# A change to a kernel

A Trainium2 kernel in raw Bass. Each change is traced through the code before it is run; then its result is given, and at the end why.

## The inputs

From the reference program:

~~~python
D_MODEL = 1024
BATCH = 1
SEQ = 1024
DEPTH = 1
DEC_BATCH = 8
DEC_SEQ = 1
PAST_LEN = 4096
PAGE_SIZE = 128
SWA_CONFIGS = ((128, 1), (512, 4), (2048, 16))
N_SWA_GROUPS = 3
SWA_HEADS = 8
SWA_HEAD_DIM = 64
SWA_WIDTH = N_SWA_GROUPS * SWA_HEADS * SWA_HEAD_DIM
SWA_OUT = SWA_HEADS * SWA_HEAD_DIM
SWA_BLOCK = 128
DN_HEADS = 8
DN_DK = 128
DN_DV = 128
DN_CONV = 4
DN_CONV_DIM = DN_HEADS * (2 * DN_DK + DN_DV)
DN_CHUNK = 64
N_EXPERT_GROUPS = 4
EXPERTS_PER_GROUP = 8
N_EXPERTS = N_EXPERT_GROUPS * EXPERTS_PER_GROUP
TOP_K_IN_GROUP = 2
D_EXPERT = 512
MOE_BLOCK = 128
EPS = 1e-6
IN_SIZES = (SWA_WIDTH, SWA_WIDTH, SWA_WIDTH, DN_CONV_DIM, DN_HEADS, DN_HEADS, DN_HEADS * DN_DV, D_MODEL, D_MODEL)
IN_WIDTH = 3 * SWA_WIDTH + DN_CONV_DIM + 2 * DN_HEADS + DN_HEADS * DN_DV + 2 * D_MODEL
kernel_name = "dilated_swa_gdn_hmoe_step"
~~~

The reference program's inputs, by name, type and shape:

~~~text
x_prompt: float32 [1, 1024, 1024]
x_sample: float32 [8, 1, 1024]
cache_swa0_kv: float32 [1, 8, 128, 2, 8, 64]
cache_swa1_kv: float32 [1, 8, 512, 2, 8, 64]
cache_swa2_kv: float32 [1, 8, 2048, 2, 8, 64]
state_dn_conv: float32 [1, 8, 3, 3072]
state_dn_S: float32 [1, 8, 8, 128, 128]
ln1_g: float32 [1, 1024]
w_in: float32 [1, 1024, 10768]
q_norm_g: float32 [1, 3, 64]
k_norm_g: float32 [1, 3, 64]
dn_conv_w: float32 [1, 4, 3072]
dn_a_log: float32 [1, 8]
dn_dt_bias: float32 [1, 8]
dn_norm_g: float32 [1, 128]
w_out_a: float32 [1, 512, 1024]
w_out_b: float32 [1, 1024, 1024]
w_o: float32 [1, 1024, 1024]
ln2_g: float32 [1, 1024]
w_rg: float32 [1, 1024, 4]
b_rg: float32 [1, 4]
w_re: float32 [1, 1024, 32]
b_re: float32 [1, 32]
w_e_gate: float32 [1, 32, 1024, 512]
w_e_up: float32 [1, 32, 1024, 512]
w_e_down: float32 [1, 32, 512, 1024]
~~~

## The kernel

This version passes the check below. Parts that the changes do not touch are left out, as marked.

~~~python
from contextlib import ExitStack
import concourse.bass as bass
from concourse import mybir
F32 = mybir.dt.float32
BF16 = mybir.dt.bfloat16
I32 = mybir.dt.int32
U32 = mybir.dt.uint32
ALU = mybir.AluOpType
ACT = mybir.ActivationFunctionType
AX = mybir.AxisListType
P = 128
D = 1024
KD = D // P
SEQ = 1024
NB = 8
TOK = SEQ + NB
NT = SEQ // P
# ... lines 18 to 21 left out
DNH, DK = 8, 128
# ... lines 23 to 30 left out
NE, NGE, EPG = 32, 4, 8
MAXH = 32
# ... lines 33 to 71 left out
SLOTS_S = (3, 4)
# ... lines 73 to 77 left out
    before = [j for j in range(n) if SLOTS[j] == SLOTS[n]]
# ... lines 79 to 105 left out
def build_constants(nc, m, pool):
    step = Chain(pool, m.pool_step)
    nc.gpsimd.iota(m.odd, pattern=[[1, P]], base=0, channel_multiplier=1).then_inc(m.iota_ready, 1)
    for ap, value in ((m.ident, 0.0), (m.ones, 1.0), (m.minus_half, -0.5)):
        step(nc.gpsimd.memset(ap, value))
    step(nc.gpsimd.affine_select(out=m.ident, in_=m.ident, compare_op=ALU.not_equal, fill=1.0, base=0,
                                 pattern=[[-1, P]], channel_multiplier=1))
    step(nc.gpsimd.tensor_copy(m.ident_b, m.ident))
def mark_odd(nc, m, dve):
    dve.wait_ge(m.iota_ready, 1)
    step = Chain(dve, m.parity_ready)
# ... lines 117 to 124 left out
def build_masks(nc, m, pool):
    step = Chain(pool, m.mask_step)
    step(nc.gpsimd.memset(m.mask_band, 0.0))
    yield
    step(nc.gpsimd.affine_select(out=m.triu, in_=m.ones, compare_op=ALU.is_ge, fill=0.0, base=0,
                                 pattern=[[1, P]], channel_multiplier=-1))
    yield
    step(nc.gpsimd.affine_select(out=m.mask_band[:, 0:P], in_=m.mask_band[:, 0:P],
                                 compare_op=ALU.is_ge, fill=NEG, base=0,
                                 pattern=[[1, P]], channel_multiplier=-1))
    yield
    step(nc.gpsimd.affine_select(out=m.mask_band[:, P:2 * P], in_=m.mask_band[:, P:2 * P],
                                 compare_op=ALU.is_ge, fill=NEG, base=0,
                                 pattern=[[-1, P]], channel_multiplier=1))
# ... lines 139 to 144 left out
    step(nc.gpsimd.affine_select(out=m.scratch_mask[:, 0:P], in_=m.scratch_mask[:, 0:P],
                                 compare_op=ALU.is_ge, fill=NEG, base=0,
                                 pattern=[[1, P]], channel_multiplier=-1))
# ... lines 148 to 151 left out
    step(nc.gpsimd.tensor_scalar(m.qk_gain[:, 0], m.qk_gain[:, 0], float(E) ** -0.5, None, ALU.mult))
def stage_norm1(nc, m):
    tiles = [(t, P) for t in range(NT)] + [(NT, NB)]
    XB = 4
    with ExitStack() as ctx:
# ... lines 157 to 162 left out
        squares_summed, rstd_ready, normed, turned, written, rstd_step = (
            semaphore(nc, m, f"n1_{x}") for x in
            ("squares_summed", "rstd_ready", "normed", "turned", "written", "rstd_step"))
        with nc.Block() as block:
# ... lines 167 to 179 left out
            def _(act):
                others = [i for i in range(len(m.small_loads)) if i != LN1]
                for t, n in tiles:
                    act.wait_ge(x_landed[t % XB], 16 * (t // XB + 1))
                    if t >= 2:
                        act.wait_ge(rstd_ready, t - 1)
                    if t >= 1:
                        act.wait_ge(squares_summed, t)
                    nc.scalar.activation(junk[0:n, :], xs[0:n, t % XB, :], ACT.Square,
                                         accum_out=ssq[0:n, t % 2, 0:1]).then_inc(squares_summed, 1)
# ... lines 190 to 192 left out
            def _(pool):
                build_constants(nc, m, pool)
                masks = build_masks(nc, m, pool)
                for t, n in tiles:
                    s = ssq[0:n, t % 2, :]
                    pool.wait_ge(squares_summed, t + 1)
# ... lines 199 to 202 left out
                    nc.gpsimd.tensor_tensor(s[:, 2:3], s[:, 1:2], m.minus_half[0:n, 0:1], ALU.pow).then_inc(rstd_ready, 1)
# ... lines 204 to 208 left out
            def _(dve):
                mark_odd(nc, m, dve)
                for t, n in tiles + [(NT + 1, 0)]:
                    if t == 1:
                        dve.wait_ge(m.ln1_landed, 16)
                    if t <= NT:
                        dve.wait_ge(rstd_ready, t + 1)
# ... lines 216 to 225 left out
            def _(pe):
                pe.wait_ge(m.pool_step, 5)
                for t, n in tiles:
# ... lines 229 to 231 left out
                    for k in range(KD):
                        last = nc.tensor.transpose(hps[:, t % 2, k, 0:n], hs[0:n, t % 2, k::KD], m.ident[0:n, 0:n])
                    last.then_inc(turned, 1)
def stage_attention(nc, m):
# ... lines 236 to 238 left out
    def rows(t):
# ... lines 240 to 244 left out
    with ExitStack() as ctx:
        def sb(name, shape, dt=F32):
            return ctx.enter_context(nc.sbuf_tensor("at_" + name, shape, dt))[:]
# ... lines 248 to 273 left out
        S = semaphores(nc, m, "at", "q_projected k_projected v_projected q_squared k_squared q_summed k_summed "
# ... lines 275 to 299 left out
        with nc.Block() as block:
# ... lines 301 to 368 left out
            def _(pe):
# ... lines 370 to 404 left out
                def turn_sample_scores(g):
                    pe.wait_ge(R["scored"], 8 * (g + 1))
                    pe.wait_ge(R["score_step"], 3 * (g + 1))
                    nc.tensor.transpose(pq[0:NB * NH, 0:P], d_score.rearrange("p b h -> p (b h)"), m.ident)
                    nc.tensor.matmul(pq[0:NB * NH, P:P + 1], d_diag.rearrange("p b h -> p (b h)"), m.ones[0:NB, 0:1],
                                     start=True, stop=True).then_inc(R["turned"], 1)
                def return_sample_probs(g):
                    pe.wait_ge(R["cols_ready"], g + 1)
                    nc.tensor.transpose(pq[:, 0:NB * NH], d_prob[:, 0:P], m.ident[0:NB * NH, 0:NB * NH])
# ... lines 414 to 435 left out
                def scores(a, hp):
                    g, t = prompt[a]
                    first = P * (not has_prev(g, t))
                    if 4 * a + hp >= 2:
                        pe.wait_ge(S["masked"], 4 * a + hp - 1)
                    for blk in range(first // P, 2):
# ... lines 442 to 446 left out
                def turn_probs(a, hp):
# ... lines 448 to 451 left out
                    for h in range(2):
                        for blk in range(not has_prev(g, t), 2):
                            c = h * 2 * P + blk * P
                            mm = nc.tensor.transpose(tps[:, c:c + P], prob[:, hp % 2, h, blk * P:(blk + 1) * P],
                                                     m.ident)
# ... lines 457 to 473 left out
                def turn_k(n):
# ... lines 475 to 478 left out
                    for hp in range(4):
                        mm = nc.tensor.transpose(tk[:, hp * P:(hp + 1) * P],
                                                 kv[:, a % 3, 0, hp * P:(hp + 1) * P], m.ident)
                    mm.then_inc(S["k_turned"], 1)
                def turn_q(n):
                    pe.wait_ge(S["q_scaled"], n + 1)
                    for hp in range(4):
                        mm = nc.tensor.transpose(tq[:, hp * P:(hp + 1) * P], sq[:, 0, hp * P:(hp + 1) * P], m.ident)
# ... lines 487 to 524 left out
            def _(dve):
                def mask_and_max(a, hp):
# ... lines 527 to 532 left out
                    first = P * (not has_prev(g, t))
                    mask = m.mask_pair if g == 2 else m.mask_band[:, first:2 * P]
                    nc.vector.tensor_tensor(prob[:, hp % 2, :, first:2 * P], sps[:, hp % 2, :, first:2 * P],
                                            bcast(mask.unsqueeze(1), [P, 2, 2 * P - first]), ALU.add
                                            ).then_inc(S["masked"], 1)
                    dve.wait_ge(S["masked"], 4 * a + hp + 1)
                    nc.vector.tensor_reduce(orow[:, a % 2, HW + 2 * hp:HW + 2 * hp + 2], prob[:, hp % 2, :, first:2 * P],
                                            AX.X, ALU.max, negate=True).then_inc(S["max_ready"], 1)
                def copy_pT(a, hp):
                    g, t = prompt[a]
                    first = P * (not has_prev(g, t))
# ... lines 544 to 546 left out
                    nc.vector.tensor_copy(pT[:, hp % 2, :, first:2 * P],
                                          tps.rearrange("p (h k) -> p h k", h=2)[:, :, first:2 * P]
# ... lines 549 to 551 left out
                def set_choices():
# ... lines 553 to 556 left out
                    nc.vector.tensor_reduce(of_b, m.ident[0:n, 0:n].rearrange("p (b h) -> p b h", b=NB), AX.X, ALU.add
                                            ).then_inc(R["set"], 1)
                    nc.vector.tensor_reduce(of_h, m.ident[0:n, 0:n].rearrange("p (b h) -> p h b", b=NB), AX.X, ALU.add
                                            ).then_inc(R["set"], 1)
                    nc.vector.tensor_reduce(own_head, m.ident.rearrange("p (j c) -> p c j", j=4)[:, 0:NH, :], AX.X, ALU.add
                                            ).then_inc(R["set"], 1)
                    dve.wait_ge(R["set"], 5)
                    for u in range(2):
                        nc.vector.tensor_reduce(own_row[:, u, 4 * u:4 * u + 4],
                                                m.ident.rearrange("p (j c) -> p j c", j=4), AX.X, ALU.add
# ... lines 567 to 576 left out
                def score_new(g):
# ... lines 578 to 583 left out
                    nc.vector.tensor_tensor(d_diag, bcast(m.ident[0:NB, 0:NB].unsqueeze(2), [NB, NB, NH]),
# ... lines 585 to 633 left out
                def scale(n, which, bank):
                    t, w = jobs[n][1], "qk".index(which)
                    r = rows(t)
# ... lines 637 to 678 left out
            def _(act):
# ... lines 680 to 694 left out
                def exps(a, hp):
                    g, t = prompt[a]
                    first = P * (not has_prev(g, t))
                    act.wait_ge(S["max_ready"], 4 * a + hp + 1)
                    for h in range(2):
                        c = 2 * hp + h
                        nc.scalar.activation(prob[:, hp % 2, h, first:2 * P],
                                             prob[:, hp % 2, h, first:2 * P], ACT.Exp,
# ... lines 703 to 705 left out
                for att, nxt in steps:
# ... lines 707 to 720 left out
                    if nxt:
# ... lines 722 to 725 left out
                        nc.scalar.activation(kv_rows(n, 1)[0:rows(t), :], pv[banded(t, 2), :], ACT.Copy
                                             ).then_inc(S["v_copied"], 1)
                    if att:
                        act.wait_ge(S["heads_done"], 4 * a + 4)
                        nc.scalar.activation(orow[:, a % 2, 0:HW], po[:, :], ACT.Copy).then_inc(S["o_ready"], 1)
            @block.gpsimd
            def _(pool):
                for n, (g, t) in enumerate(jobs):
                    r = rows(t)
                    for which in "kq":
# ... lines 736 to 751 left out
                        nc.gpsimd.tensor_tensor(dst[0:r, :].rearrange("p (h e) -> p h e", h=NH),
                                                sq[0:r, w, :].rearrange("p (h e) -> p h e", h=NH),
                                                bcast(m.qk_gain[0:r, w, g, :].unsqueeze(1), [r, NH, E]),
                                                ALU.mult).then_inc(S[which + "_normed"], 1)
                pool.wait_ge(S["o_ready"], len(prompt))
def stage_deltanet(nc, m):
    G3, C3 = 3, TOK // 3
    NC = NT
    with ExitStack() as ctx:
        def sb(name, shape, dt=F32):
            return ctx.enter_context(nc.sbuf_tensor("dn_" + name, shape, dt))[:]
        work, at = m.ring[:, 0:3, :].rearrange("p a b -> p (a b)"), [0]
        def carve(n):
            at[0] += n
            return work[:, at[0] - n:at[0]]
# ... lines 767 to 788 left out
        S_ = sb("S", [P, 2, P])
# ... lines 790 to 807 left out
        S = semaphores(nc, m, "dn", "ba_done gates_stepped dve_step g_ready gc_done act_gates gates_ready projected "
# ... lines 809 to 812 left out
                       "ds_done S_ready o_added o_squared o_summed o_rstd o_scaled o_turned oT_ready "
# ... lines 814 to 825 left out
        with nc.Block() as block:
            @block.sync
            def _(sp):
# ... lines 829 to 833 left out
                for h in range(DNH):
# ... lines 835 to 842 left out
                    if h >= 1:
                        sp.wait_ge(S["S_ready"], NC * h)
                        sp.dma_start(m.p_S[h - 1], S_[:, (h - 1) % 2, :]).then_inc(S_stored[(h - 1) % 2], 16)
                sp.wait_ge(S["S_ready"], NC * DNH)
# ... lines 847 to 850 left out
            def _(pe):
# ... lines 852 to 860 left out
                def turn_ba():
                    pe.wait_ge(S["ba_kept"], 4)
                    for i in range(2):
                        nc.tensor.transpose(x[1][:, i, :], baT[:, i * P:(i + 1) * P], m.ident)
                    nc.tensor.transpose(x[1][0:NB, 2, 0:16], baT[0:16, 2 * P:2 * P + NB], m.ident[0:16, 0:16]
                                        ).then_inc(S["ba_turned"], 1)
                def turn_conv():
                    pe.wait_ge(S["rows_landed"], 32)
                    for cw in range(24):
                        mm = nc.tensor.transpose(conv_ps[cw // 16][:, cw % 16, 0:28], conv_rows[:, cw * P:(cw + 1) * P],
                                                 m.ident[0:28, 0:28])
# ... lines 872 to 961 left out
                def turn_keys_values(h, i):
# ... lines 963 to 966 left out
                    elif h:
                        pe.wait_ge(S["S_ready"], NC * h)
                    for c in range(4):
                        mm = nc.tensor.transpose(side_bank[u][:, c, :], own(src, 4 * u + c), m.ident)
# ... lines 971 to 978 left out
                def turn_o(h, u):
# ... lines 980 to 982 left out
                    for c in range(4):
                        mm = nc.tensor.transpose(side_bank[u][:, c, :], o_all[:, 4 * u + c, :], m.ident)
# ... lines 985 to 1040 left out
                def recur(h, c, point):
                    q, k = (cm[:, h % 2, w, c * P:(c + 1) * P] for w in range(2))
                    n = NC * h + c
                    state = S_[:, h % 2, :]
                    if point == 0:
                        if c:
                            pe.wait_ge(S["S_ready"], n)
# ... lines 1048 to 1053 left out
                        nc.tensor.matmul(ks_ps, k, state, start=True, stop=True).then_inc(S["ks_done"], 1)
# ... lines 1055 to 1058 left out
                        nc.tensor.matmul(qs_ps, q, state, start=True, stop=True).then_inc(S["qs_done"], 1)
# ... lines 1060 to 1085 left out
            def _(act):
# ... lines 1087 to 1099 left out
                def evacuate(h, part, j):
# ... lines 1101 to 1105 left out
                    else:
# ... lines 1107 to 1111 left out
                        ins = nc.scalar.activation(raw[:, 3 + j * C3:3 + (j + 1) * C3], bank, ACT.Copy)
# ... lines 1113 to 1117 left out
                def square(h, part):
# ... lines 1119 to 1124 left out
                    at = slice(0, TOK) if part == "q" else slice(SEQ, TOK)
                    nc.scalar.activation(sqs[:, at], cm[:, h % 2, WPOS[part], at], ACT.Square).then_inc(S["squared"], 1)
# ... lines 1127 to 1134 left out
                def first_T(h):
                    for u in range(2):
                        act.wait_ge(S["turned_T"], 2 * h + u + 1)
                        nc.scalar.activation(half(T, u), xq[u], ACT.Copy).then_inc(S["T_ready"], 1)
                def levels(h):
                    for lev in range(6):
                        for u in range(2):
# ... lines 1142 to 1147 left out
                            nc.scalar.activation(half(M, u)[own], xq[u][own], ACT.Copy).then_inc(S["M_copied"], 1)
# ... lines 1149 to 1153 left out
                def recur(h, c, point):
                    n = NC * h + c
                    if point == 0:
# ... lines 1157 to 1159 left out
                        nc.scalar.activation(qs, qs_ps, ACT.Copy, scale=egc[:, c, h:h + 1]
                                             ).then_inc(S["qs_scaled"], 1)
                    elif point == 1:
# ... lines 1163 to 1165 left out
                        nc.scalar.activation(vn, v_ps, ACT.Copy, scale=weight[:, h % 2, c:c + 1]
# ... lines 1167 to 1209 left out
            def _(dve):
# ... lines 1211 to 1286 left out
                def weigh(h, u):
# ... lines 1288 to 1292 left out
                    step(nc.vector.tensor_tensor(half(U_, u), x[2], bcast(m.ident.unsqueeze(1), [P, 4, P]), ALU.mult))
# ... lines 1294 to 1307 left out
                def first_Tt(h, u):
                    first = half(Ttb, u)
# ... lines 1310 to 1314 left out
                    step(nc.vector.tensor_tensor(first, half(Uc, u), bcast(blocks[:, 0, :].unsqueeze(1), [P, 4, 64]),
                                                 ALU.mult))
                    nc.vector.tensor_tensor(first, bcast(blocks[:, 6, :].unsqueeze(1), [P, 4, 64]), first, ALU.subtract
# ... lines 1318 to 1395 left out
                def recur(h, c, point):
                    n = NC * h + c
                    state = S_[:, h % 2, :]
# ... lines 1399 to 1403 left out
                    elif point == 2:
                        dve.wait_ge(S["ds_done"], n + 1)
                        nc.vector.scalar_tensor_tensor(out=state, in0=state, scalar=egt[:, c, h:h + 1],
                                                       in1=ds_ps, op0=ALU.mult, op1=ALU.add
                                                       ).then_inc(S["S_ready"], 1)
# ... lines 1409 to 1418 left out
                        for point in range(3):
                            if h >= 0:
                                recur(h, c, point)
                            if h + 1 < DNH:
                                beside(h + 1, 3 * c + point)
                    if h + 1 < DNH:
                        levels(h + 1)
                    else:
                        sum_o(h)
                        scale_o(h)
                        dve.wait_ge(S["evac_act"], 12 * (h + 1))
                        keep_o(h, 0)
                        keep_o(h, 1)
            @block.gpsimd
            def _(pool):
                step = Chain(pool, S["pool_step"])
                def tap0(h, part):
                    i = W_ORDER.index(part)
                    cw = 8 * WPOS[part] + h
                    n = 3 * h + i
                    pool.wait_ge(S["evac_act"], 12 * h + 3 * i + 3)
                    if n == 0:
                        pool.wait_ge(S["conv_ready"], 4)
                    if n:
                        pool.wait_ge(S["silu_done"], n)
                    nc.gpsimd.tensor_scalar(conv[:, 0:SEQ], raw[:, 0:SEQ], m.conv_w[:, cw, 0:1], None, ALU.mult
                                            ).then_inc(S["tap0"], 1)
                    nc.gpsimd.tensor_copy(m.tails[:, cw, :], raw[:, SEQ:SEQ + 11]).then_inc(S["tails_kept"], 1)
                def root(h):
                    pool.wait_ge(S["k_summed"], 2 * h + 2)
                    if h:
                        pool.wait_ge(S["kv_ready"], 4 * h)
                    nc.gpsimd.tensor_tensor(root_nk, nk, plus_half, ALU.pow).then_inc(S["root_ready"], 1)
                def masked(h, lev):
                    if lev == 0:
                        pool.wait_ge(S["Uc_ready"], 2 * h + 2)
                    if lev >= 2:
                        pool.wait_ge(S["M_done"], 12 * h + 2 * (lev - 2) + 2)
                    elif h:
# ... lines 1458 to 1463 stand in the diff
                step(nc.gpsimd.memset(level, 0.0))
                for lev, s in enumerate((1, 2, 4, 8, 16, 32)):
                    view = level[:, lev, :].rearrange("p (b x r) -> p b x r", x=2, r=s)[:, :, 1, :]
                    step(nc.gpsimd.memset(view, 1.0))
                    step(nc.gpsimd.affine_select(out=view, in_=view, compare_op=ALU.is_ge, fill=0.0, base=0,
                                                 pattern=[[-2 * s, P // (2 * s)], [0, s]], channel_multiplier=1))
                    step(nc.gpsimd.affine_select(out=view, in_=view, compare_op=ALU.is_ge, fill=0.0, base=s - 1,
                                                 pattern=[[2 * s, P // (2 * s)], [0, s]], channel_multiplier=-1))
                nc.gpsimd.tensor_tensor(blocks[:, 0:6, :], level[:, :, lo], level[:, :, hi], ALU.add
                                        ).then_inc(S["blocks_ready"], 1)
                nc.gpsimd.tensor_tensor(blocks[:, 6, :], m.ident[:, lo], m.ident[:, hi], ALU.add
                                        ).then_inc(S["blocks_ready"], 1)
                pool.wait_ge(S["blocks_ready"], 2)
                def rstd_o(h):
                    pool.wait_ge(S["o_summed"], h + 1)
                    step(nc.gpsimd.tensor_scalar(st_o[:, 1, :], st_o[:, 0, :], 1.0 / DK, None, ALU.mult))
                    step(nc.gpsimd.tensor_tensor(st_o[:, 1, :], st_o[:, 1, :], nq[:, h % 2], ALU.add))
                    nc.gpsimd.tensor_tensor(st_o[:, 2, :], st_o[:, 1, :], m.minus_half[:, 0:NC], ALU.pow
                                            ).then_inc(S["o_rstd"], 1)
                for h in range(-1, DNH):
                    if h + 1 < DNH:
                        g = h + 1
                        tap0(g, "k")
                        tap0(g, "q")
                        root(g)
                        masked(g, 0)
                        masked(g, 1)
                        tap0(g, "v")
                        pool.wait_ge(S["silu_done"], 3 * g + 3)
                        pool.wait_ge(S["evac_act"], 12 * g + 12)
                        step(nc.gpsimd.tensor_copy(m.dn_s[:, :, g, :], cm[:, g % 2, :, SEQ:TOK]))
                        masked(g, 2)
                    if h >= 0:
                        rstd_o(h)
                    if h + 1 < DNH:
                        for lev in range(3, 5):
                            masked(h + 1, lev)
                norms = m.norm_s.rearrange("p w h -> p (w h)")
                pool.wait_ge(S["ssq_kept"], 2 * DNH)
                step(nc.gpsimd.tensor_tensor(norms, norms, m.minus_half[0:NB, 0:2 * DNH], ALU.pow))
def stage_decode_deltanet(nc, m):
    HB = DNH * NB
    with ExitStack() as ctx:
        def sb(name, shape, dt=F32):
            return ctx.enter_context(nc.sbuf_tensor("dd_" + name, shape, dt))[:]
        def ps(name, shape):
            return ctx.enter_context(nc.psum_tensor("dd_" + name, shape, F32))[:]
        state = [m.ring[:, j, :].rearrange("p (b h v) -> p b h v", b=4, h=DNH) for j in SLOTS_S]
        diag = sb("diag", [NB, 4, DNH, NB])
        beta, eg, qk, vnew, o, o2, rstd, junk = (sb(x, [P, DNH, NB]) for x in
                                                 ("beta", "eg", "qk", "vnew", "o", "o2", "rstd", "junk"))
        r = sb("r", [P, 2, DNH, NB])
# ... lines 1516 to 1528 stand in the diff
            @block.sync
            def _(sp):
                for c in (("ga", 0), ("ga", 1), ("gb", 0), ("gb", 1)):
                    load_chunk(sp, m, m.plan.index(c))
                sp.wait_ge(S["tails_copied"], 6)
                sp.dma_start(m.p_conv, tail_rows[0:3]).then_inc(m.outputs_stored, 16)
                sp.dma_start(m.s_conv[:, 2, :], tail_rows[3:11]).then_inc(m.outputs_stored, 16)
                m.n_outputs += 2
                sp.wait_ge(m.outputs_stored, 16 * m.n_outputs)
                for i in range(2):
                    sp.wait_ge(S["S_ready"], 32 * (i + 1))
                    sp.dma_start(m.s_S[4 * i:4 * i + 4].rearrange("b h k v -> k (b h) v"),
                                 state[i].rearrange("p b h v -> p (b h) v")).then_inc(m.outputs_stored, 16)
                m.n_outputs += 2
            @block.tensor
            def _(pe):
                pe.wait_ge(S["diag_ready"], 5)
                nc.tensor.matmul(small[:, 0:4 * HB], m.ones[0:NB, :], diag.rearrange("p w h b -> p (w h b)"),
# ... lines 1547 to 1563 stand in the diff
                    if j >= 2:
                        pe.wait_ge(S["outer_ready"], 4 * (j - 1))
                    for c in range(4):
                        b, h = pairs[4 * j + c]
                        mm = nc.tensor.matmul(spread[:, j % 2, c, :], bcast(v_scaled[:, h, b:b + 1], [P, P]), m.ident,
                                              start=True, stop=True)
                    mm.then_inc(S["v_spread"], 1)
                    if j == 0:
# ... lines 1572 to 1577 stand in the diff
                for w, src in enumerate((m.beta_all[0:NB, NT, :], m.g_all[0:NB, NT, :], m.norm_s[:, 0], m.norm_s[:, 1])):
                    nc.vector.tensor_tensor(diag[:, w], bcast(src.unsqueeze(2), [NB, DNH, NB]),
                                            bcast(m.ident[0:NB, 0:NB].unsqueeze(1), [NB, DNH, NB]), ALU.mult
                                            ).then_inc(S["diag_ready"], 1)
                nc.vector.tensor_tensor(qkprod, q, k, ALU.mult).then_inc(S["diag_ready"], 1)
                dve.wait_ge(S["eg_ready"], 1)
                def at(i):
                    return small[:, i * HB:(i + 1) * HB].rearrange("p (h b) -> p h b", h=DNH)
                step(nc.vector.tensor_copy(beta, at(0)))
                step(nc.vector.tensor_copy(r[:, 0], at(2)))
                step(nc.vector.tensor_scalar(r[:, 1], at(3), float(DK) ** -0.5, None, ALU.mult))
                step(nc.vector.tensor_tensor(eg_k, eg, r[:, 0], ALU.mult))
                step(nc.vector.tensor_tensor(eg_q, eg, r[:, 1], ALU.mult))
                step(nc.vector.tensor_tensor(qk, at(4), r[:, 0], ALU.mult))
                step(nc.vector.tensor_tensor(qk, qk, r[:, 1], ALU.mult))
                dve.wait_ge(S["multiplied"], 1)
                step(nc.vector.tensor_tensor(junk, eg_k, products[:, :, :, 1], ALU.mult))
                step(nc.vector.tensor_tensor(junk, v, junk, ALU.subtract))
                step(nc.vector.tensor_tensor(vnew, beta, junk, ALU.mult))
                nc.vector.tensor_tensor(v_scaled, vnew, r[:, 0], ALU.mult).then_inc(S["vnew_ready"], 1)
                step(nc.vector.tensor_tensor(o, eg_q, products[:, :, :, 0], ALU.mult))
                step(nc.vector.tensor_tensor(junk, qk, vnew, ALU.mult))
                step(nc.vector.tensor_tensor(o, o, junk, ALU.add))
                nc.vector.tensor_tensor(o2, o, o, ALU.mult).then_inc(S["vnew_ready"], 1)
                step(nc.vector.tensor_tensor(o, o, z, ALU.mult))
                step(nc.vector.tensor_scalar(o, o, m.dn_gain[:, 0:1], None, ALU.mult))
                dve.wait_ge(S["squares_summed"], 1)
                nc.vector.tensor_scalar(junk, at(5), 1.0 / DK, EPS, ALU.mult, ALU.add).then_inc(S["mean_ready"], 1)
                for n, (b, h) in enumerate(pairs):
                    dve.wait_ge(S["outer_ready"], n + 1)
                    s = state[b // 4][:, b % 4, h, :]
                    nc.vector.scalar_tensor_tensor(s, s, eg[:, h, b:b + 1], outer[:, n // 4 % 2, n % 4, :], ALU.mult,
                                                   ALU.add).then_inc(S["S_ready"], 1)
                dve.wait_ge(S["rstd_ready"], 1)
                step(nc.vector.tensor_tensor(m.oBT[:, :, SEQ:TOK], o, rstd, ALU.mult))
            @block.gpsimd
            def _(pool):
                pool.wait_ge(S["mean_ready"], 1)
                nc.gpsimd.tensor_tensor(rstd, junk, m.minus_half[:, 0:HB].rearrange("p (h b) -> p h b", h=DNH), ALU.pow
                                        ).then_inc(S["rstd_ready"], 1)
            @block.scalar
            def _(act):
# ... lines 1620 to 1629 stand in the diff
                        act.wait_ge(S["v_spread"], j + 1)
                        if j >= 2:
# ... lines 1632 to 1637 stand in the diff
    if t == NT:
        return m.mix0[:, k, 256:256 + NB]
    if t < 2:
        return m.mix0[:, k, t * P:(t + 1) * P]
    return m.hT[:, k, (t - 2) * P:(t - 1) * P]
def stage_mix(nc, m):
    with ExitStack() as ctx:
        def sb(name, shape, dt=F32):
            return ctx.enter_context(nc.sbuf_tensor("mx_" + name, shape, dt))[:]
        o_in = sb("o_in", [P, NG, OROW])
        second = m.mix0.rearrange("p k t -> p (k t)")[:, 0:NG * OROW].rearrange("p (g c) -> p g c", g=NG)
        lses = sb("lse", [P, 2, NG, NH])
        weight = sb("weight", [P, NG, NH])
        top, total = (sb(x, [P, NH]) for x in ("top", "total"))
        oAT = sb("oAT", [P, 2, 4, 256 + NB])
        gates = sb("gates", [P, 2, 256 + NB])
        part = sb("part", [P, 2, 256 + NB])
        w_a = sb("w_a", [P, 2, 4, P])
        prod = ctx.enter_context(nc.psum_tensor("mx_prod", [P, 6, 512], F32))[:]
        ya_ps = ctx.enter_context(nc.psum_tensor("mx_ya", [P, 512], F32))[:]
        oA_ps = ctx.enter_context(nc.psum_tensor("mx_oA", [P, 4, P], F32))[:]
        S = semaphores(nc, m, "mx", "ln_done lse_ready exp_done merge_step oA_ready oA_turned oAT_ready "
                       "gb_done wb_done ga_done gate_ready ya_done part_done gated mix_ready zeros_ready y_cleared")
        w_a_landed = [semaphore(nc, m, f"mx_w_a_landed{i}") for i in range(2)]
        zeros = m.tails.rearrange("p c r -> p (c r)")[:, 0:256]
        y_cleared = m.y_scr.rearrange("(p f r) (c n) -> p f (r c) n", p=P, r=4, n=256)
        fills = y_cleared.shape[1]
        o_landed, second_landed = (semaphore(nc, m, "mx_" + n) for n in ("o_landed", "second_landed"))
        w_out_a = m.w_out_a.rearrange("(k p) n -> p k n", p=P)
        units = [(j, c) for j in range(4) for c in range(8)]
        UNITS = len(units)
        tiles_of = [(0, 1), (2, 3), (4, 5), (6, 7, 8)]
        turns_at = {0: [0], 1: [1], 23: [8]}
        merges_at = {}
        for j in range(1, 4):
            merges_at[8 * j - 7] = tiles_of[j][0]
            merges_at[8 * j - 4] = tiles_of[j][1]
            turns_at[8 * j - 5] = [tiles_of[j][0]]
            turns_at[8 * j - 2] = [tiles_of[j][1]]
# ... lines 1677 to 1681 left out
        with nc.Block() as block:
# ... lines 1683 to 1721 left out
            def _(pe):
# ... lines 1723 to 1748 left out
                def turn_oA(t):
# ... lines 1750 to 1753 left out
                    for c in range(4):
                        mm = nc.tensor.transpose(oA_ps[:, c, 0:r], tile_rows(t)[0:r, 0, c * P:(c + 1) * P],
                                                 m.ident[0:r, 0:r])
# ... lines 1757 to 1777 left out
            def _(act):
# ... lines 1779 to 1790 left out
                def keep_oA(t):
# ... lines 1792 to 1795 left out
                    at = t * P - MIX_GROUPS[j][0]
                    nc.scalar.activation(oAT[:, j % 2, :, at:at + r], oA_ps[:, :, 0:r], ACT.Copy).then_inc(S["oAT_ready"], 1)
# ... lines 1798 to 1822 left out
            def _(dve):
                step = Chain(dve, S["merge_step"])
                def merge(t):
                    r = TILES[t][1]
                    rows = tile_rows(t)
                    den = rows[0:r, :, HW + NH:OROW]
                    l, w, tp, s = lses[0:r, t % 2], weight[0:r], top[0:r], total[0:r]
                    dve.wait_ge(S["ln_done"], t + 1)
                    step(nc.vector.tensor_tensor(l, l, rows[0:r, :, HW:HW + NH], ALU.subtract))
# ... lines 1832 to 1839 left out
                    o = rows[0:r, :, 0:HW]
# ... lines 1841 to 1881 left out
def stage_residual(nc, m):
    with ExitStack() as ctx:
        def sb(name, shape, dt=F32):
            return ctx.enter_context(nc.sbuf_tensor("rs_" + name, shape, dt))[:]
# ... lines 1886 to 1892 left out
        S = semaphores(nc, m, "rs", "x1_done x1_ready squared mean_ready rstd_ready h_ready h_turned hT_ready "
# ... lines 1894 to 1896 left out
        with nc.Block() as block:
# ... lines 1898 to 1918 left out
            def _(pe):
                def turn(t, r):
# ... lines 1921 to 1923 left out
                    for k in range(KD):
                        mm = nc.tensor.transpose(h_ps[:, k, 0:r], hs[0:r, t % 2, k::KD], m.ident[0:r, 0:r])
# ... lines 1926 to 1963 left out
            def _(dve):
# ... lines 1965 to 1976 left out
                for t, r in TILES:
# ... lines 1978 to 1980 left out
                    for half in range(2):
# ... lines 1982 to 1984 left out
                        at = slice(0, P) if t < NT else slice(32 * half, 32 * half + r)
                        nc.vector.tensor_tensor(x1[0:r, c], x1_ps[at, t % 2, half, :], xs[at, t % 2, c], ALU.add
                                                ).then_inc(S["x1_ready"], 1)
                    dve.wait_ge(S["rstd_ready"], t + 1)
# ... lines 1989 to 1998 left out
            def _(act):
                for t, r in TILES:
                    act.wait_ge(S["x1_ready"], 2 * t + 2)
                    if t >= 2:
                        act.wait_ge(S["mean_ready"], t - 1)
# ... lines 2004 to 2008 left out
            def _(pool):
                for t, r in TILES:
                    s = stat[0:r, t % 2]
                    pool.wait_ge(S["squared"], t + 1)
                    nc.gpsimd.tensor_scalar(s[:, 1:2], s[:, 0:1], 1.0 / D, EPS, ALU.mult, ALU.add
                                            ).then_inc(S["mean_ready"], 1)
                    pool.wait_ge(S["mean_ready"], t + 1)
                    if t >= 2:
                        pool.wait_ge(S["h_ready"], t - 1)
                    nc.gpsimd.tensor_tensor(s[:, 2:3], s[:, 1:2], m.minus_half[0:r, 0:1], ALU.pow
                                            ).then_inc(S["rstd_ready"], 1)
CE = mybir.EngineType
# ... lines 2021 to 2023 left out
def stage_route(nc, m):
    T = NT + 1
    with ExitStack() as ctx:
        def sb(name, shape, dt=F32):
            return ctx.enter_context(nc.sbuf_tensor("rt_" + name, shape, dt))[:]
# ... lines 2029 to 2036 left out
        top = sb("top", [P, 4, T])
# ... lines 2038 to 2047 left out
        before = sb("before", [P, T + 1, NE])
# ... lines 2049 to 2052 left out
        first = sb("first", [P, 2, NE])
# ... lines 2054 to 2073 left out
        S = semaphores(nc, m, "rt", "iotas step exp_done shifted second_ready pool_step consts hots_ready ranked "
                       "begun_ready owners_counted owners_ready one_hots_ready tokens_placed")
        lg = m.logits[:, :, 0:4]
        le_all = m.logits[:, :, 4:36].rearrange("p t (g e) -> p t g e", g=NGE)
        with nc.Block() as block:
            @block.sync
            def _(sp):
                sp.wait_ge(S["owners_ready"], 1)
                first = nc.values_load(m.block_expert[0:1, 0:1], engines=(CE.SP,), min_val=0, max_val=NE - 1)
                load_expert(sp, m, 0, first, 0)
                load_expert(sp, m, 1, first, 0)
# ... lines 2085 to 2114 left out
            def _(dve):
# ... lines 2116 to 2178 left out
                step(nc.vector.tensor_tensor(on_expert, shifted_ends, bcast(m.ident[:, 0:NE].unsqueeze(1), [P, 3, NE]),
# ... lines 2180 to 2185 left out
                step(nc.vector.tensor_tensor(first, ends, blocks, ALU.subtract))
# ... lines 2187 to 2196 left out
                first_light, first_heavy = first[:, 0], first[:, 1]
# ... lines 2198 to 2233 left out
def stage_experts(nc, m):
    rows_of = (P, LIGHT)
    with ExitStack() as ctx:
        def sb(name, shape, dt=F32):
            return ctx.enter_context(nc.sbuf_tensor("ex_" + name, shape, dt))[:]
# ... lines 2239 to 2250 left out
        S = semaphores(nc, m, "ex", "column_ready fetch_next all_stored padded")
# ... lines 2252 to 2259 left out
        def expert_of(i, p):
            at = bass.ds(i + MAXH * p, 1) if not isinstance(i, int) else slice(i + MAXH * p, i + MAXH * p + 1)
            return nc.values_load(m.block_expert[0:1, at], engines=(CE.SP,), min_val=0, max_val=NE - 1)
        with nc.Block() as block:
# ... lines 2264 to 2311 left out
            def _(pe):
                n = pairs(CE.PE)
                def turn_x(p):
                    for half in range(2):
                        for c in range(4):
                            k = 4 * half + c
                            mm = nc.tensor.transpose(x_ps[:, k, :], x[:, p, k::KD], m.ident)
                        mm.then_inc(x_turned[p], 1)
                def turn_hid(p):
                    for k in range(4):
                        mm = nc.tensor.transpose(h_ps[:, k, :], hid[:, p, k::4], m.ident)
# ... lines 2323 to 2407 left out
            def _(act):
# ... lines 2409 to 2412 left out
                with act.Fori(0, n) as i:
# ... lines 2414 to 2417 left out
                    for p in range(2):
                        r = rows_of[p]
                        act.wait_ge(y_stored[p], i * 16 + 1)
                        for half in range(2):
                            side = slice(0, P) if p == 0 else (low, high)[half]
                            act.wait_ge(down_done[p], i * 2 + half + 1)
                            nc.scalar.activation(y[0:r, p, 512 * half:512 * (half + 1)], y_ps[side, half, :], ACT.Copy
# ... lines 2425 to 2430 left out
def stage_combine(nc, m):
    rows = m.ring.rearrange("p a b -> p (a b)")
    y = [[rows[:, (2 * t + i) * D:(2 * t + i + 1) * D] for i in range(2)] for t in range(NT + 1)]
# ... lines 2434 to 2485 left out
def build(nc, a, out):
# ... lines 2487 to 2492 left out
    m.x_sample = a["x_sample"].rearrange("b t d -> (b t) d")
    m.w_in_v = a["w_in"].rearrange("a (p k) n -> (a p) k n", k=KD)
    m.w_out_a = a["w_out_a"].rearrange("a k n -> (a k) n")
    m.w_out_b = a["w_out_b"].rearrange("a k n -> (a k) n")
    m.w_o = a["w_o"].rearrange("a k n -> (a k) n")
    m.p_swa = [out[f"p_swa{g}"].rearrange("a b t k h e -> (a b t) (k h e)") for g in range(NG)]
    m.s_swa = [out[f"s_swa{g}"].rearrange("a b t k h e -> (a b t) k (h e)") for g in range(NG)]
    m.q_scr = nc.dram_tensor("q_s_scratch", [NB, NG * HW], F32, kind="Internal").ap()
    m.o_s_scr = nc.dram_tensor("o_s_scratch", [NB, NG, OROW], F32, kind="Internal").ap()
    m.conv_w_rows = a["dn_conv_w"].rearrange("a i c -> (a i) c")
    m.conv_state_rows = a["state_dn_conv"].rearrange("a b i c -> (a b i) c")
    m.s_conv = out["s_conv"].rearrange("a b i c -> (a b) i c")
    m.p_conv = out["p_conv"].rearrange("a b i c -> (a b i) c")
    m.p_S = out["p_S"].rearrange("a b h k v -> (a b h) k v")
    m.s_S = out["s_S"].rearrange("a b h k v -> (a b) h k v")
    m.state_S = a["state_dn_S"].rearrange("a b h k v -> (a b) h k v")
    m.caches = [a[f"cache_swa{g}_kv"].rearrange("a b t k h e -> t (a b) (k h e)") for g in range(NG)]
    m.o_scr = nc.dram_tensor("o_scratch", [SEQ, NG, OROW], F32, kind="Internal").ap()
    m.y_scr = nc.dram_tensor("y_scratch", [2 * MAXH * P, D], F32, kind="Internal").ap()
    m.y_prompt = out["y_prompt"].rearrange("a t d -> (a t) d")
    m.y_sample = out["y_sample"].rearrange("b t d -> (b t) d")
    m.w_e_gate, m.w_e_up, m.w_e_down = (a[n].rearrange("a e k n -> (a e) k n") for n in
                                        ("w_e_gate", "w_e_up", "w_e_down"))
    m.h2_scr = nc.dram_tensor("h_scratch", [TOK, D], F32, kind="Internal").ap()
    ctx = ExitStack()
    with ctx:
        def sb(name, shape, dt=F32):
            return ctx.enter_context(nc.sbuf_tensor(name, shape, dt))[:]
        m.hT = sb("hT", [P, KD, TOK])
        m.ring = sb("ring", [P, RING, SLOT])
        m.ident, m.ones, m.triu = (sb(x, [P, P]) for x in ("ident", "ones", "triu"))
        m.oBT = sb("oBT", [P, DNH, TOK])
        early = m.oBT.rearrange("p h t -> p (h t)")[0:NB]
        m.q_s = early[:, 0:NG * HW].rearrange("p (g c) -> p g c", g=NG)
        m.kv_s = early[:, NG * HW:3 * NG * HW].rearrange("p (g w c) -> p g w c", g=NG, w=2)
        m.w_ba = sb("w_ba", [P, KD, 16])
        m.dt_bias, m.neg_a = (sb(x, [P, DNH]) for x in ("dt_bias", "neg_a"))
        m.beta_all, m.g_all = (sb(x, [P, NT + 1, DNH]) for x in ("beta_all", "g_all"))
# ... lines 2531 to 2537 stand in the diff
        m.scratch_mask = m.oBT[:, 6, 0:2 * P]
        m.odd = m.oBT[:, 5, 0:P].bitcast(I32)
        m.odd_f = m.oBT[:, 5, P:2 * P]
        late = m.oBT.rearrange("p h t -> p (h t)")[:, 3 * NG * HW:]
        m.mask_band, m.mask_pair = late[:, 2560:2816], late[:, 2816:2944]
        m.mask_decay = sb("mask_decay", [P, P], BF16)
        m.iota_ready, m.parity_ready = (nc.alloc_semaphore(x) for x in ("iota_ready", "parity_ready"))
        m.minus_half = sb("minus_half", [P, 128])
        m.ln1 = sb("ln1", [P, KD])
        m.ln2 = sb("ln2", [P, KD])
        m.w_router = sb("w_router", [P, KD, 36])
        m.b_router = sb("b_router", [P, 36])
        m.logits = m.conv_state.rearrange("p c b i -> p (c b i)")[:, 0:36 * (NT + 1)].rearrange("p (t n) -> p t n", n=36)
        at = m.conv_state.rearrange("p c b i -> p (c b i)")[:, 36 * (NT + 1):]
        m.row_w = at[:, 0:18].rearrange("p (i t) -> p i t", i=2)
        m.dest_u = at[:, 18:36].bitcast(U32).rearrange("p (i t) -> p i t", i=2)
        m.n_pairs = at[:, 36:37].bitcast(I32)
        m.block_expert = at[:, 40:40 + 2 * MAXH].bitcast(I32)
        m.row_token = at[:, 110:110 + COLS].bitcast(U32)
# ... lines 2557 to 2562 stand in the diff
        m.expert_landed = [[nc.alloc_semaphore(f"expert_{w}_landed{p}") for p in range(2)]
                           for w in ("gate", "up", "down")]
        m.S_landed = [nc.alloc_semaphore(f"S_landed{i}") for i in range(2)]
        m.small_landed, m.ln1_landed = (nc.alloc_semaphore(x) for x in ("small_landed", "ln1_landed"))
        m.outputs_stored = nc.alloc_semaphore("outputs_stored")
        m.pool_step, m.mask_step = (nc.alloc_semaphore(x) for x in ("pool_step", "mask_step"))
        m.small_loads = [
            (m.w_router[:, :, 0:4], a["w_rg"].rearrange("a (p k) n -> (a p) k n", k=KD)),
            (m.w_router[:, :, 4:36], a["w_re"].rearrange("a (p k) n -> (a p) k n", k=KD)),
            (m.b_router[:, 0:4], a["b_rg"].to_broadcast([P, 4])),
            (m.b_router[:, 4:36], a["b_re"].to_broadcast([P, 32])),
            (m.w_ba, m.w_in_v[:, :, COL_BETA:COL_BETA + 16]),
            (m.dt_bias, a["dn_dt_bias"].to_broadcast([P, DNH])),
            (m.neg_a, a["dn_a_log"].to_broadcast([P, DNH])),
            (m.dn_gain, a["dn_norm_g"].rearrange("a (p c) -> (a p) c", c=1)),
            (m.ln1, a["ln1_g"].rearrange("a (p k) -> (a p) k", k=KD)),
            (m.ln2, a["ln2_g"].rearrange("a (p k) -> (a p) k", k=KD)),
            (m.qk_gain[:, 0], a["q_norm_g"].rearrange("a g e -> a (g e)").to_broadcast([P, NG * E]).rearrange("p (g e) -> p g e", g=NG)),
            (m.qk_gain[:, 1], a["k_norm_g"].rearrange("a g e -> a (g e)").to_broadcast([P, NG * E]).rearrange("p (g e) -> p g e", g=NG)),
        ]
        stages = [stage_norm1, stage_attention, stage_deltanet, stage_decode_deltanet, stage_mix_residual,
                  stage_route, stage_experts, stage_combine]
        for stage in stages:
            stage(nc, m)
            end_stage(nc, m)
        with nc.Block() as block:
            @block.sync
            def _(sp):
                sp.wait_ge(m.outputs_stored, 16 * m.n_outputs)
def kernel(**inputs):
    import numpy as np
    import concourse.bacc as bacc
    from concourse.bass_utils import run_bass_kernel_spmd
    nc = bacc.Bacc("TRN2", target_bir_lowering=False, num_devices=1)
    arrays = {"in_" + n: np.ascontiguousarray(inputs[n]) for n in _SHAPES}
    a = {n: nc.dram_tensor("in_" + n, shape, F32, kind="ExternalInput").ap() for n, shape in _SHAPES.items()}
    out = {n: nc.dram_tensor("out_" + n, shape, F32, kind="ExternalOutput").ap() for n, shape in _OUTS}
    build(nc, a, out)
    r = run_bass_kernel_spmd(nc, [arrays], core_ids=[0])
    return tuple(r.results[0]["out_" + n] for n, _ in _OUTS)
~~~

## The check

Each version is built for the chip and then run in the instruction-level simulator with its race detector on. The run must end, and the outputs must be finite and agree with the reference within bounds. A version can fail by a data race, a semaphore race, a deadlock, NaN or inf, wrong values, a read of memory that it has not written, or a refusal by the build. The simulator fills memory that was never written with NaN and refuses most reads of bytes that still belong to an earlier tile.

## Change 1, to the kernel above

~~~diff
--- before.py
+++ after.py
@@ -1458,6 +1458,7 @@
                         pool.wait_ge(S["M_done"], 12 * (h - 1) + (10 if lev == 0 else 8))
                     nc.gpsimd.tensor_tensor(Us[lev % 2], Uc, bcast(blocks[:, 1 + lev, :].unsqueeze(1), [P, NC, 64]),
                                             ALU.mult).then_inc(S["Us_ready"], 1)
+                step(nc.gpsimd.memset(m.dn_flat[:, 4 * DNH * NB:], 0.0))
                 step(nc.gpsimd.memset(Tt, 0.0))
                 step(nc.gpsimd.memset(is_hi, 0.0))
                 step(nc.gpsimd.memset(is_hi[hi], 1.0))
@@ -1516,13 +1517,16 @@
         eg_k, eg_q, v_scaled = (sb(x, [P, DNH, NB]) for x in ("eg_k", "eg_q", "v_scaled"))
         qkprod = sb("qkprod", [P, DNH, NB])
         outer = sb("outer", [P, 2, 4, DK])
-        tail_rows = sb("tail_rows", [11, 24 * P])
+        shared = sb("shared", [P, 24 * P])
+        tail_rows = shared[0:11]
+        rows = shared[:, 0:2048].rearrange("p (r n) -> p r n", r=4)
         small = ps("small", [P, 512])
-        products = ps("products", [P, 512])[:, 0:2 * HB].rearrange("p (h b w) -> p h b w", h=DNH, b=NB)
         spread = ps("spread", [P, 2, 4, DK])
-        tails = ps("tails", [P, 4, 512])[0:11]
+        large = ps("large", [P, 4, 512])
+        tails = large[0:11]
+        products = large.rearrange("p r n -> p (r n)").rearrange("p (b h x) -> p h b x", b=NB, h=DNH)
         S = semaphores(nc, m, "dd", "diag_ready gates_spread eg_ready step qk_spread multiplied vnew_ready v_spread "
-                       "outer_ready S_ready squares_summed mean_ready rstd_ready tails_turned tails_copied")
+                       "outer_ready S_ready squares_summed mean_ready rstd_ready tails_turned tails_copied rows_done rows_kept")
         q, k, v, z = (m.dn_s[:, w] for w in range(4))
         pairs = [(b, h) for b in range(NB) for h in range(DNH)]
         with nc.Block() as block:
@@ -1547,17 +1551,27 @@
                                  start=True, stop=True)
                 nc.tensor.matmul(small[:, 4 * HB:5 * HB], m.ones, qkprod.rearrange("p h b -> p (h b)"),
                                  start=True, stop=True).then_inc(S["gates_spread"], 1)
-                for j in range(6):
+                def turn_tails(j):
                     if j >= 4:
                         pe.wait_ge(S["tails_copied"], j - 3)
+                    else:
+                        pe.wait_ge(S["vnew_ready"], 2)
                     for c in range(4):
                         mm = nc.tensor.transpose(tails[:, j % 4, c * P:(c + 1) * P], m.tails[:, 4 * j + c, :], m.ident)
                     mm.then_inc(S["tails_turned"], 1)
                 for n, (b, h) in enumerate(pairs):
                     if n % 32 == 0:
                         pe.wait_ge(m.S_landed[n // 32], 16)
-                    mm = nc.tensor.matmul(products[:, h, b, :], state[b // 4][:, b % 4, h, :], m.dn_s[:, 0:2, h, b],
-                                          start=True, stop=True)
+                    r, i, at = n // 16, n // 4 % 4, 32 * (n % 4)
+                    first = 4 * (h * NB + b)
+                    mm = nc.tensor.matmul(large[at:at + 32, r, i * P:(i + 1) * P], m.dn_flat[:, first:first + 32],
+                                          state[b // 4][:, b % 4, h, :], start=True, stop=True)
+                    if n % 16 == 15:
+                        mm.then_inc(S["rows_done"], 1)
+                for r in range(4):
+                    pe.wait_ge(S["rows_kept"], r + 1)
+                    for i in range(4):
+                        mm = nc.tensor.transpose(large[:, r, i * P:(i + 1) * P], rows[:, r, i * P:(i + 1) * P], m.ident)
                 mm.then_inc(S["multiplied"], 1)
                 pe.wait_ge(S["vnew_ready"], 1)
                 for j in range(16):
@@ -1572,6 +1586,8 @@
                         pe.wait_ge(S["vnew_ready"], 2)
                         nc.tensor.matmul(small[:, 5 * HB:6 * HB], m.ones, o2.rearrange("p h b -> p (h b)"),
                                          start=True, stop=True).then_inc(S["squares_summed"], 1)
+                    if 2 <= j < 8:
+                        turn_tails(j - 2)
             @block.vector
             def _(dve):
                 step = Chain(dve, S["step"])
@@ -1620,10 +1636,13 @@
                 act.wait_ge(S["gates_spread"], 1)
                 nc.scalar.activation(eg.rearrange("p h b -> p (h b)"), small[:, HB:2 * HB], ACT.Exp
                                      ).then_inc(S["eg_ready"], 1)
-                for j in range(6):
+                def keep_tails(j):
                     act.wait_ge(S["tails_turned"], j + 1)
                     nc.scalar.activation(tail_rows[:, 512 * j:512 * (j + 1)], tails[:, j % 4, :], ACT.Copy
                                          ).then_inc(S["tails_copied"], 1)
+                for r in range(4):
+                    act.wait_ge(S["rows_done"], r + 1)
+                    nc.scalar.activation(rows[:, r], large[:, r], ACT.Copy).then_inc(S["rows_kept"], 1)
                 for n, (b, h) in enumerate(pairs):
                     j, c = divmod(n, 4)
                     if c == 0:
@@ -1632,6 +1651,8 @@
                             act.wait_ge(S["S_ready"], 4 * (j - 1))
                     nc.scalar.activation(outer[:, j % 2, c, :], spread[:, j % 2, c, :], ACT.Copy, scale=k[:, h, b:b + 1]
                                          ).then_inc(S["outer_ready"], 1)
+                    if c == 3 and 3 <= j < 9:
+                        keep_tails(j - 3)
 TILES = [(t, P) for t in range(NT)] + [(NT, NB)]
 MIX_GROUPS = [(256 * j, 256 if j < 3 else 256 + NB) for j in range(4)]
 def mixed_tokens(m, t, k):
@@ -2531,7 +2552,6 @@
         m.conv_w = sb("conv_w", [P, 24, 4])
         m.conv_state = sb("conv_state", [P, 24, NB, 3])
         m.tails = sb("tails", [P, 24, 11])
-        m.dn_s = sb("dn_s", [P, 4, DNH, NB])
         m.dn_gain = sb("dn_gain", [P, 1])
         m.norm_s = sb("norm_s", [NB, 2, DNH])
         m.ident_b = sb("ident_b", [P, P], BF16)
@@ -2557,6 +2577,8 @@
         x1 = m.oBT.rearrange("p h t -> p (h t)")
         m.x1 = [x1[:, t * D:(t + 1) * D] for t in range(NT)] + [m.hT[0:NB, 0, 0:D]]
         m.qk_gain = sb("qk_gain", [P, 2, NG, E])
+        m.dn_flat = m.qk_gain.rearrange("p w g e -> p (w g e)")[:, 0:4 * DNH * NB + 32]
+        m.dn_s = m.dn_flat[:, 0:4 * DNH * NB].rearrange("p (h b w) -> p w h b", h=DNH, b=NB)
         m.q_column = sb("q_column", [P, NG])
         m.q_gain = a["q_norm_g"]
         m.w_landed = [nc.alloc_semaphore(f"w_landed{i}") for i in range(RING)]
~~~

### Trace

1. Hunks in order.
   - Deltanet, Pool: adds `memset(m.dn_flat[:, 4 * DNH * NB:], 0.0)`, flat columns 256 to 287, through the `pool_step` chain.
   - Decode allocation: `shared` [128, 3072] replaces `tail_rows`. `tail_rows` is its partitions 0 to 10, and `rows` is its columns 0 to 2047 as [P, 4, 512]. PSUM `large` (four banks) carries both `tails` and `products`. New semaphores are `rows_done` and `rows_kept`.
   - Decode PE: the tail transposes become `turn_tails`; the 64 product matmuls swap operands and write 32-partition strips; 16 transposes follow.
   - Decode PE loop: `turn_tails(j - 2)` for j = 2 to 7.
   - Decode ACT: four copies `large` to `rows`; `keep_tails(j - 3)` after group j = 3 to 8.
   - `build`: `dn_s` loses its own buffer; `dn_flat` and `dn_s` become views of `qk_gain`.

2. Aliasing of `qk_gain`. It holds 2·3·64 = 384 floats per partition, and `dn_flat` takes 4·8·8 + 32 = 288. Is anything still reading the gains when `dn_s` is written? The printed readers are Pool's scale in `build_masks` (norm1) and Pool's `bcast(m.qk_gain[0:r, w, g, :]...)` in attention. The DMA into it is in `small_loads`, before those reads. The writers of `dn_s` and the new memset are Pool instructions in deltanet, a later stage behind `end_stage`. Attention's Pool ends with `pool.wait_ge(S["o_ready"], len(prompt))`, after its gain reads, whose results feed that chain. No later printed stage names `qk_gain`. The body of `end_stage` is left out.

3. Layout of `dn_s`. The view `p (h b w) -> p w h b` puts (w, h, b) at 4·(8h + b) + w. `tensor_copy(m.dn_s[:, :, g, :], cm[:, g % 2, :, SEQ:TOK])` writes all four w for head g, columns 32g to 32g+31, for g = 0 to 7: columns 0 to 255. The matmul reads `first:first + 32`, `first = 4 * (h * NB + b)`. For (b, h) = (0, 0) this is 0 to 31; for (3, 4) it is 140 to 171; for (7, 7) it is 252 to 283. The last reads 28 pad columns, which the memset of 256 to 287 has written. It stays in bounds and is never unwritten. `k[:, h, b:b + 1]` is still a [P, 1] operand.

4. Does the extra `step` shift a count that someone waits on? `Chain` appears to keep its own count. The consumers' printed hand-off is `blocks_ready`, unaffected, and attached after the chained memsets. Waits on deltanet's `pool_step` by other engines, if any, are in lines left out. The memset target is SBUF, legal for Pool, and its bytes are disjoint from the `dn_s` copies.

5. Space. PSUM: `small` 1, `spread` 2 (1024 floats), `large` 4: 7 banks against 8 before. SBUF: `shared` reserves the same 12 KiB per partition as the 11-row tensor did, and `dn_s` frees 1 KiB.

6. Product matmuls. `r, i, at = n // 16, n // 4 % 4, 32 * (n % 4)`. For n = 0: strip 0:32, bank 0, columns 0:128. For n = 37: r 2, i 1, at 32. For n = 63: r 3, i 3, at 96. Stationary is [128, 32], moving state is [128, 128], output is [32, 128], one bank. Every bank gets four strips by four column blocks, all 128 × 512 written. Each group is one `start=True` matmul. The Trainium skill's PSUM page says `first_mm` clears bits over the bank and written quadrants, not data, so earlier blocks survive and nothing accumulates afterwards. Strips at 0, 32, 64 and 96 are column tiles; the TensorE page names all four starts as legal, and the four share row group 0 to 127, so the warning about different row tiles in one bank does not apply. Whether the builder derives position 96 without an explicit argument is not visible.

7. Content. Strip row 0 is q·state and row 1 is k·state for pair (b, h); rows 2 to 31 are finite leftovers. ACT waits `rows_done` r+1, attached at n = 15, 31, 47, 63, and copies [128, 512] to `rows[:, r]`. PE then transposes block (r, i) back: element (v, 32·(n%4) + x) lands at flat r·512 + i·128 + 32·(n%4) + x = 32n + x. `products` is `p (b h x) -> p h b x`, with n = 8b + h and x of 32, so `products[:, h, b, 0]` is q and 1 is k, exactly what DVE multiplies by `eg_q` and `eg_k`.

8. Bank conflict in this phase? ACT reads bank r while PE fills bank r+1 or later. PE rewrites bank r only after `rows_kept` r+1, so ACT's read of that bank is complete. With r = 0: PE has issued all 64 matmuls, waits 1, transposes into bank 0 while ACT may read banks 1 to 3. No shared bank. DVE reads after `multiplied`, attached to the sixteenth transpose; matmuls complete in program order, so that covers all 16. DVE's stepped read across four banks is one PSUM input beside an SBUF one.

9. Does `turn_tails` overwrite `products` too early? It waits `vnew_ready` 2 for j < 4, and for j = 4, 5 `tails_copied` 1, 2, which come later still. DVE issues `junk` from products[..., 1] and `o` from products[..., 0] through `step`, then `o2` with the second `vnew_ready`. Both reads precede it through chained waits. This closes at that line.

10. Does `keep_tails` overwrite `rows` before PE read it? ACT waits `tails_turned` j+1, on a PE transpose issued after the 16 transposes that read `rows`; PE completes in order. SP stores `tail_rows` only after `tails_copied` 6.

11. Deadlock check.
    - PE needs ACT in the rows phase; ACT gets there after `gates_spread`, which PE signals first, and `eg_ready` releases DVE.
    - PE iteration 2 waits `outer_ready` 4, then `turn_tails(0)`, giving `tails_turned` 1. PE iteration 3 waits 8, giving `v_spread` 4. ACT j = 3 needs `v_spread` 4 and `S_ready` 8 (from n = 7, which needs `outer_ready` 8), then `keep_tails(0)` passes.
    - PE iteration 6 waits `outer_ready` 20, that is ACT j = 4, whose predecessor j = 3 already did `keep_tails(0)`; `tails_copied` 1 is met. PE iteration 7 waits 24, then `tails_copied` 2, from ACT after j = 4.
    - ACT j = 8 needs `tails_turned` 6, from PE iteration 7. Six turns and six copies match SP's 6.
    - DVE's `squares_summed` comes from PE j = 0, before any tail work. No cycle.

12. Tail banks. `turn_tails(4)` rewrites bank 0 after copy 0; `turn_tails(5)` rewrites bank 1 after copy 1. During copy 1 PE may write banks 2, 3 or 0. No collision.

13. Weighing: no printed line yields a race, wrong index, unwritten read or cycle. The riskiest new access is `turn_tails` over `products`, closed by `pe.wait_ge(S["vnew_ready"], 2)`. The residual doubts are the builder's handling of an output at partition 96 and unseen users of `qk_gain` or `pool_step`. The forecast is that the check passes.

Verdict before the run: it passes the check (chance of passing: 83 in 100).

### Result

The version passed the check.

## Why change 1 passed

A near version was refused by the build:

~~~text
AssertionError: ran out of SBUF while allocating tensor ex_y (dt.float32[128, 2, 1024]); need 8192B, have 8160B (base=221184, top=229344)
  line 2622, in kernel: build(nc, a, out)
  line 2608, in build: stage(nc, m)
  line 2266, in stage_experts: y = sb("y", [P, 2, D])
  line 2259, in sb: return ctx.enter_context(nc.sbuf_tensor("ex_" + name, shape, dt))[:]
~~~

From that version to this one:

~~~diff
--- before.py
+++ after.py
@@ -2553,6 +2553,4 @@
         m.conv_state = sb("conv_state", [P, 24, NB, 3])
         m.tails = sb("tails", [P, 24, 11])
-        m.dn_flat = sb("dn_s", [P, 4 * DNH * NB + 32])
-        m.dn_s = m.dn_flat[:, 0:4 * DNH * NB].rearrange("p (h b w) -> p w h b", h=DNH, b=NB)
         m.dn_gain = sb("dn_gain", [P, 1])
         m.norm_s = sb("norm_s", [NB, 2, DNH])
@@ -2580,4 +2578,6 @@
         m.x1 = [x1[:, t * D:(t + 1) * D] for t in range(NT)] + [m.hT[0:NB, 0, 0:D]]
         m.qk_gain = sb("qk_gain", [P, 2, NG, E])
+        m.dn_flat = m.qk_gain.rearrange("p w g e -> p (w g e)")[:, 0:4 * DNH * NB + 32]
+        m.dn_s = m.dn_flat[:, 0:4 * DNH * NB].rearrange("p (h b w) -> p w h b", h=DNH, b=NB)
         m.q_column = sb("q_column", [P, NG])
         m.q_gain = a["q_norm_g"]
~~~

The tightest point is SBUF space. The strip matmul reads `m.dn_flat[:, first:first + 32]`, so the last pair, `first` = 252, needs columns up to 283, past the 256 of the old `dn_s`. The near version gave this a separate tensor of 288 floats, 1152 B against 1024 B. Its message says `ex_y` needs 8192 B and has 8160 B, 32 B short. The lines that differ put `m.dn_flat` inside `m.qk_gain` instead, freeing those 1152 B and leaving 1120 B after `ex_y`. That arithmetic comes from the message and the code.

The alias holds because `qk_gain` has 2·3·64 = 384 floats, of which 288 are used, and its printed readers are in the norm1 and attention stages, before deltanet writes `dn_s`. `end_stage` separates the stages, though its body is not printed. The pad is written by `memset(m.dn_flat[:, 4 * DNH * NB:], 0.0)`. Without that line the last strips would read leftover gains, but those give only strip rows that `products[:, :, :, 0]` and `[..., 1]` never use (not run).

The other sharing, `turn_tails` over `products`, is held by `pe.wait_ge(S["vnew_ready"], 2)`, since DVE attaches the second increment to `o2`, after both reads of `products`. The simulator pass does not settle the chip.

The trace in hindsight. The forecast was right. Steps 2, 5 and 9 decided it: the lifetime of `qk_gain`, the space and the `vnew_ready` wait. Step 5 noted that `dn_s` frees 1 KiB but did not say how little room the kernel has: keeping a separate `dn_flat` was enough to be refused, by 32 B. The result settles for the builder and simulator the doubt in step 6 about an output starting at partition 96, and the doubts in step 13 about unseen users of `qk_gain` or `pool_step`. Step 4 guessed that `Chain` keeps its own count, and step 9 rested on `Chain` ordering the two `products` reads before `o2`; its body is left out. Step 2 relied on `end_stage`, also left out.

To carry over. When a widened operand window forces padding onto a persistent buffer in a nearly full SBUF, add up the bytes at the tightest later stage; if the buffer is moved onto another tensor instead, check its size, that its last reader is in an earlier stage, and who writes the pad.
